# A change to a kernel

A Trainium2 kernel in Tile for eight cores. Each change is traced through the code before it is run; then its result is given, and at the end why.

## The inputs

From the reference program:

~~~python
D_MODEL = 1024
BATCH = 1
SEQ = 512
DEPTH = 2
GRID_W = 64
NA_HEADS = 8
NA_HEAD_DIM = 64
NA_WIN_ROWS = 8
NA_WIN_COLS = 16
NA_WIDTH = NA_HEADS * NA_HEAD_DIM
MLA_HEADS = 8
MLA_Q_RANK = 384
MLA_KV_RANK = 256
MLA_NOPE_DIM = 64
MLA_ROPE_DIM = 32
MLA_V_DIM = 64
MLA_WIDTH = MLA_HEADS * MLA_V_DIM
ROPE_BASE = 10000.0
Q_BLOCK = 128
N_EXPERTS = 16
EC_CAPACITY = 2
EXPERT_FF = 1024
PLE_DIM = 256
RMS_EPS = 1e-6
IN_SPLITS = [NA_WIDTH, NA_WIDTH, NA_WIDTH, MLA_Q_RANK, MLA_KV_RANK, MLA_ROPE_DIM, D_MODEL, D_MODEL]
IN_COLS = sum(IN_SPLITS)
IN_CUTS = [int(c) for c in np.cumsum(IN_SPLITS)[:-1]]
kernel_name = "hybrid_na_mla_ec_moe_encoder"
_drawn_inputs = setup_float32
def setup_float32(seed: int = 0) -> dict:
    key = jax.random.key(0)
    ks = jax.random.split(key, 24)
    def nrm(k, shape, scale):
        return jax.random.normal(k, shape, jnp.float32) * scale
    def gain(k, shape):
        return 1.0 + 0.01 * jax.random.normal(k, shape, jnp.float32)
    L, D = DEPTH, D_MODEL
    return {
        "x": nrm(ks[0], (BATCH, SEQ, D), 1.0),
        "p": nrm(ks[1], (DEPTH, BATCH, SEQ, PLE_DIM), 1.0),
        "norm_mix": gain(ks[2], (L, D)),
        "w_in": nrm(ks[3], (L, D, IN_COLS), D ** -0.5),
        "na_rpb": nrm(ks[4], (L, NA_HEADS, 2 * NA_WIN_ROWS - 1, 2 * NA_WIN_COLS - 1), 0.02),
        "mla_q_norm": gain(ks[5], (L, MLA_Q_RANK)),
        "mla_wq_up": nrm(ks[6], (L, MLA_Q_RANK, MLA_HEADS * (MLA_NOPE_DIM + MLA_ROPE_DIM)), MLA_Q_RANK ** -0.5),
        "mla_kv_norm": gain(ks[7], (L, MLA_KV_RANK)),
        "mla_wkv_up": nrm(ks[8], (L, MLA_KV_RANK, MLA_HEADS * (MLA_NOPE_DIM + MLA_V_DIM)), MLA_KV_RANK ** -0.5),
        "w_na_o": nrm(ks[9], (L, NA_WIDTH, D), NA_WIDTH ** -0.5),
        "w_mla_o": nrm(ks[10], (L, MLA_WIDTH, D), MLA_WIDTH ** -0.5),
        "w_out": nrm(ks[11], (L, D, D), D ** -0.5),
        "norm_moe": gain(ks[12], (L, D)),
        "w_router": nrm(ks[13], (L, D, N_EXPERTS), D ** -0.5),
        "moe_w1": nrm(ks[14], (L, N_EXPERTS, D, EXPERT_FF), D ** -0.5),
        "moe_w3": nrm(ks[15], (L, N_EXPERTS, D, EXPERT_FF), D ** -0.5),
        "moe_w2": nrm(ks[16], (L, N_EXPERTS, EXPERT_FF, D), EXPERT_FF ** -0.5),
        "norm_ple": gain(ks[17], (L, D)),
        "ple_gate_w": nrm(ks[18], (L, D, D), D ** -0.5),
        "ple_w": nrm(ks[19], (L, PLE_DIM, D), PLE_DIM ** -0.5),
        "norm_final": gain(ks[20], (D,)),
    }
def setup_float32(seed=0):
    import zlib
    import numpy as np
    out = dict(_drawn_inputs(seed))
    spreads = {}
    factors = {'norm_mix': 8.0,
     'na_rpb': 8.0,
     'mla_q_norm': 8.0,
     'mla_kv_norm': 8.0,
     'norm_moe': 4.176,
     'norm_ple': 185.445,
     'norm_final': 200.0}
    for name, (base, spread) in spreads.items():
        noise = np.random.default_rng([zlib.crc32(name.encode()), seed]).standard_normal(out[name].shape)
        drawn = base * np.exp(spread * noise) if base else spread * noise
        out[name] = __import__('jax').numpy.asarray(drawn.astype(out[name].dtype))
    for name, factor in factors.items():
        out[name] = (out[name] * factor).astype(out[name].dtype)
    return out
def setup_inputs():
    return {k: jnp.asarray(v).astype(jnp.bfloat16) for k, v in setup_float32(0).items()}
~~~

## The kernel

This version passes the check below. Parts that the changes do not touch are left out, as marked.

~~~python
import numpy as np
import ml_dtypes
import concourse.bass as bass
from concourse import mybir
BF = mybir.dt.bfloat16
F16 = mybir.dt.float16
F32 = mybir.dt.float32
A = mybir.AluOpType
AF = mybir.ActivationFunctionType
AX = mybir.AxisListType
CORES = ("core_a", "core_b", "hbm")
GROUP = [list(range(8))]
NEG = -30000.0
EPS = 1e-6
NT2 = 18
NW = 8
E = mybir.EngineType
def input_shard_spec():
    return {
        "x": (None, CORES, None),
        "p": (None, None, CORES, None),
        "na_rpb": (None, CORES, None, None),
        "moe_w1": (None, CORES, None, None),
        "moe_w3": (None, CORES, None, None),
        "moe_w2": (None, CORES, None, None),
    }
def _win_start(c):
    return int(np.clip(c - 8, 0, 48))
BLK_START = [0, 8, 24, 32]
KIND_OF_BLK = [0, 1, 1, 2]
KIND_DELTA = [0, -8, -16]
# ... lines 32 to 39 left out
    mask = np.zeros((128, 3, 8, 32), np.float32)
    for kind, j in ((0, 0), (1, 1), (2, 3)):
# ... lines 42 to 72 left out
def kernel(tc, ins, outs):
    nc = tc.nc
    tabs = _tables()
    dram = {k: nc.inline_tensor(v, name="tab_" + k) for k, v in tabs.items()}
    pid = nc.sync.partition_id()
    rpb_pad = nc.dram_tensor("rpb_pad", [2, 15, 64], BF, kind="Internal")
    out = outs[0]
    with tc.sbuf_pool(name="const", bufs=1) as cp, tc.sbuf_pool(name="wts", bufs=1) as wp, \
            tc.sbuf_pool(name="work", bufs=1) as sp, tc.psum_pool(name="ps", bufs=8) as pp, \
            tc.manual_schedule(engines={E.PE, E.Activation, E.DVE, E.Pool, E.SP}):
        def psum():
            return pp.tile([128, 512], F32, name="bank", tag="bank")
        def t2(name, shape=(128, 8, 64), dt=F32):
            return sp.tile(list(shape), dt, name=name, tag="t2", bufs=NT2)
        ident = cp.tile([128, 128], F32, name="ident")
        identb = cp.tile([128, 128], BF, name="identb")
        identh = cp.tile([128, 128], F16, name="identh")
        misc = cp.tile([128, 128], F32, name="misc")
        thr = cp.tile([128, 15, 64], BF, name="thr")
        rope = cp.tile([128, 2, 64], F32, name="rope")
        ones = cp.tile([128, 128], F32, name="ones")
        bones = cp.tile([128, 128], F32, name="bones")
        id2 = cp.tile([128, 64], BF, name="id2")
        x_tok = t2("x_tok", (64, 1024), BF)
        p_tok = t2("p_tok", (64, 2, 256), BF)
        grow = cp.tile([66, 128], BF, name="grow")
        g32 = cp.tile([128, 66], F32, name="g32")
        eps2 = cp.tile([64, 2], F32, name="eps2")
        mhalf = cp.tile([64, 2], F32, name="mhalf")
        wrout = cp.tile([128, 2, 8, 16], BF, name="wrout")
        rpbs = cp.tile([15, 2, 64], BF, name="rpbs")
        bias_t = [cp.tile([128, 3, 256], BF, name=f"bias{i}") for i in range(2)]
        gatew = cp.tile([1, 8], F32, name="gatew")
        nc.sync.dma_start(out=x_tok[:], in_=ins["x"][0, :, :])
        nc.scalar.dma_start(out=identb[:], in_=dram["identb"][:, :])
        nc.sync.dma_start(out=grow[0:16, :], in_=ins["norm_mix"].rearrange("l (k p) -> (l k) p", p=128))
        nc.scalar.dma_start(out=grow[16:32, :], in_=ins["norm_moe"].rearrange("l (k p) -> (l k) p", p=128))
        nc.sync.dma_start(out=grow[32:48, :], in_=ins["norm_ple"].rearrange("l (k p) -> (l k) p", p=128))
        nc.scalar.dma_start(out=grow[48:56, :], in_=ins["norm_final"].rearrange("(k p) -> k p", p=128))
        nc.sync.dma_start(out=grow[56:62, :], in_=ins["mla_q_norm"].rearrange("l (k p) -> (l k) p", p=128))
        nc.scalar.dma_start(out=grow[62:66, :], in_=ins["mla_kv_norm"].rearrange("l (k p) -> (l k) p", p=128))
        nc.sync.dma_start(out=ident[:], in_=dram["ident"][:, :])
        nc.vector.memset(ones[:], 1.0)
        nc.scalar.activation(gatew[0:1, 4:8], ones[0:1, 0:4], AF.Exp)
        gate_ins = [None]
        def gated(d):
            if gate_ins[0] is not None:
                tc.add_manual_dep(d.ins, gate_ins[0], mybir.DependencyInfo(mybir.DependencyClass.Sync, mybir.DependencyReason.DATA), reason="pace")
        def wchunk(name, src, tag="w", bufs=NW, shape=(128, 8, 512)):
            t = wp.tile(list(shape), BF, name=name, tag=tag, bufs=bufs)
            gated(nc.sync.dma_start(out=t[:], in_=src))
            return t
        W = [{}, {}]
        def kp(ap):
            return ap.rearrange("(k p) c -> p k c", p=128)
        def load_lat(l):
            w = W[l]
            win = kp(ins["w_in"][l])
            w["lat"] = wp.tile([128, 8, 704], BF, name=f"wlat{l}", tag="wlat", bufs=1)
            gated(nc.sync.dma_start(out=w["lat"][:, :, 0:672], in_=win[:, :, 1536:2208]))
        def load_up(l):
            w = W[l]
            w["qup"] = wchunk(f"wqup{l}", kp(ins["mla_wq_up"][l]), tag="wqup", bufs=1, shape=(128, 3, 768))
            w["kvup"] = wchunk(f"wkvup{l}", kp(ins["mla_wkv_up"][l]), tag="wkvup", bufs=1, shape=(128, 2, 1024))
        def load_heads(l):
            w = W[l]
            win = kp(ins["w_in"][l])
            w["nq"] = wp.tile([128, 8, 192], BF, name=f"wnq{l}", tag="wnq", bufs=1)
            for i, o in enumerate((0, 1024, 512)):
                gated(nc.sync.dma_start(out=w["nq"][:, :, 64 * i:64 * i + 64], in_=win[:, :, bass.ds(pid * 64 + o, 64)]))
            w["g"] = wp.tile([128, 8, 256], BF, name=f"wg{l}", tag="wg", bufs=1)
            for i in range(2):
                gated(nc.sync.dma_start(out=w["g"][:, :, 128 * i:128 * i + 128], in_=win[:, :, bass.ds(pid * 128 + 2208 + 1024 * i, 128)]))
        def load_o(l):
            W[l]["oa"] = wchunk(f"woa{l}", kp(ins["w_na_o"][l]), shape=(128, 4, 1024))
            W[l]["ob"] = wchunk(f"wob{l}", kp(ins["w_mla_o"][l]), shape=(128, 4, 1024))
        def load_out(l):
            wo = kp(ins["w_out"][l])
            W[l]["out"] = [wchunk(f"wout{l}_{i}", wo[:, :, 512 * i:512 * i + 512]) for i in range(2)]
        def load_moe(l, e, names):
            d = W[l].setdefault(f"moe{e}", {})
            for n in names:
                src = kp(ins["moe_" + n][l, e])
                d[n] = [wchunk(f"{n}_{l}_{e}_{i}", src[:, :, 512 * i:512 * i + 512]) for i in range(2)]
        def load_ple(l):
            src = kp(ins["ple_gate_w"][l])
            W[l]["pw"] = wchunk(f"pw{l}", kp(ins["ple_w"][l]), tag="pw", bufs=1, shape=(128, 2, 1024))
            W[l]["pg"] = [wchunk(f"pg{l}_{i}", src[:, :, 512 * i:512 * i + 512]) for i in range(2)]
        nc.vector.memset(rpbs[:], 0.0)
        nc.scalar.dma_start(out=rpbs[:, :, 16:47], in_=ins["na_rpb"][:, 0, :, :].rearrange("l a b -> a l b"))
        load_lat(0)
        load_up(0)
        load_heads(0)
        for b in range(0, 128, 32):
            nc.sync.dma_start(out=rope[b:b + 32, :, :], in_=dram["rope"][bass.ds(pid, 1), :, :, :].rearrange("o d t c -> (o d) t c"))
        gts = []
        mask = t2("mask", (128, 3, 256), BF)
        onehot = [t2(f"onehot{i}", (120, 8, 128), BF) for i in range(2)]
        def load_consts():
            nc.sync.dma_start(out=rpb_pad[:, :, :].rearrange("l a b -> a l b"), in_=rpbs[:])
            gated(nc.sync.dma_start(out=mask[:], in_=dram["mask"][:, :].rearrange("p (a b) -> p a b", a=3)))
            for ch in range(2):
                gated(nc.sync.dma_start(out=onehot[ch][:], in_=dram["onehot"][:, 1024 * ch:1024 * ch + 1024].rearrange("p (b c) -> p b c", b=8)))
            for l in range(2):
                gt = sp.tile([120, 2, 48], BF, name="gt", tag="gt", bufs=2)
                for ch in range(2):
                    src = bass.AP(rpb_pad[:, :, :].tensor, l * 960 + ch * 8, [[64, 15], [1, 8], [1, 48]])
                    nc.sync.dma_start(out=gt[:, ch, :], in_=src)
                gts.append(gt)
            for l in range(2):
                gated(nc.sync.dma_start(out=p_tok[:, l, :], in_=ins["p"][l, 0, :, :]))
            gated(nc.sync.dma_start(out=misc[:], in_=dram["misc"][:, :]))
            for l in range(2):
                gated(nc.sync.dma_start(out=wrout[:, l], in_=ins["w_router"][l].rearrange("(k p) e -> p k e", p=128)))
        nc.vector.memset(mhalf[:], -0.5)
        nc.vector.memset(eps2[:, 0:1], 384.0 * EPS)
# ... lines 189 to 193 left out
        warmsrc = cp.tile([128, 512], BF, name="warmsrc")
        nc.gpsimd.memset(warmsrc[:], 0.0)
        def warm(n):
            ps = psum()
            for _ in range(n):
                nc.tensor.matmul(ps[:], identb[:], warmsrc[:], start=True, stop=True)
        def split(src, shape, name, lo=True, scale=None):
            hi = sp.tile(shape, F16, name=name + "_hi", tag=name + "_hi")
# ... lines 202 to 207 left out
            lw = sp.tile(shape, F16, name=name + "_lo", tag=name + "_lo")
# ... lines 209 to 213 left out
        def col_rstd(reds, eps, name, between=None):
# ... lines 215 to 219 left out
            sm = sp.tile([64, n], F32, name="sm" + name, tag=f"sm{n}", bufs=2)
            if n == 1:
                nc.vector.tensor_scalar(out=sm[:], in0=ps[0:64, 0:1], scalar1=eps, scalar2=None, op0=A.add)
            else:
                nc.vector.tensor_tensor(out=sm[:], in0=ps[0:64, 0:n], in1=eps, op=A.add)
            rsd = sp.tile([64, n], F32, name="rsd" + name, tag=f"rsd{n}", bufs=2)
            nc.gpsimd.tensor_tensor(out=rsd[:], in0=sm[:], in1=mhalf[:, 0:n], op=A.pow)
            dgn = sp.tile([64, n, 64], F32, name="dgn" + name, tag=f"dgn{n}")
            nc.vector.tensor_tensor(out=dgn[:], in0=ident[0:64, 0:64].unsqueeze(1).to_broadcast([64, n, 64]),
                                    in1=rsd[:].unsqueeze(2).to_broadcast([64, n, 64]), op=A.mult)
            if between is not None:
                between()
            nc.tensor.matmul(ps[:, 64:64 + 64 * n], ones[0:64, :], dgn[:].rearrange("p a b -> p (a b)"), start=True, stop=True)
            return ps[:, 64:64 + 64 * n]
        HV = (slice(0, 4), slice(4, 8))
        def rms_apply(xt, gain, lo=True, f32=False):
            sq, xg, h = t2("sq"), t2("xg"), t2("h")
            for v in HV:
                nc.scalar.activation(sq[:, v], xt[:, v], AF.Square)
            nc.gpsimd.tensor_tensor(out=xg[:], in0=xt[:], in1=gain.unsqueeze(2).to_broadcast([128, 8, 64]), op=A.mult)
            rs = col_rstd([[sq[:, k, :] for k in range(8)]], 1024.0 * EPS, "n")
            for v in HV:
                nc.vector.tensor_tensor(out=h[:, v], in0=xg[:, v], in1=rs.unsqueeze(1).to_broadcast([128, 4, 64]), op=A.mult)
            if f32:
                return h
            hi = sp.tile([128, 8, 64], F16, name="h_hi", tag="h_hi")
            for v in HV:
                nc.scalar.copy(hi[:, v], h[:, v])
            if not lo:
                return [hi]
            lw = sp.tile([128, 8, 64], F16, name="h_lo", tag="h_lo")
            for v in HV:
                nc.vector.tensor_sub(lw[:, v], h[:, v], hi[:, v])
            return [hi, lw]
        def accum(ps, pairs):
            n = len(pairs)
            for i, (lt, rt) in enumerate(pairs):
                nc.tensor.matmul(ps, lt, rt, start=(i == 0), stop=(i == n - 1))
        def mark():
            gate_ins[0] = nc.gpsimd.memset(gatew[0:1, 0:1], 0.0).ins.name
        def coll(outs):
            cm = tc.collective(replica_groups=GROUP, shared_outs=outs, sems=len(outs))
            return cm, cm.__enter__()
        def close(cm):
            cm.__exit__(None, None, None)
        xt = sp.tile([128, 8, 64], F32, name="xt0", tag="xt", bufs=2)
        psx = pp.tile([128, 8, 64], BF, name="psx", tag="bank")
        for k in range(8):
            nc.tensor.transpose(psx[:, k, :], x_tok[:, k * 128:(k + 1) * 128], identb[0:64, 0:64])
        nc.vector.tensor_copy(xt[:], psx[:])
        psg = pp.tile([128, 66], BF, name="psg", tag="bank")
        nc.tensor.transpose(psg[:], grow[:], identb[0:66, 0:66])
        nc.vector.tensor_scalar(out=g32[:, 0:56], in0=psg[:, 0:56], scalar1=32.0, scalar2=None, op0=A.mult)
        nc.vector.tensor_scalar(out=g32[:, 56:62], in0=psg[:, 56:62], scalar1=float(np.sqrt(384.0)), scalar2=None, op0=A.mult)
        nc.vector.tensor_scalar(out=g32[:, 62:66], in0=psg[:, 62:66], scalar1=16.0, scalar2=None, op0=A.mult)
        def gain(i, l):
            return g32[:, 16 * i + 8 * l:16 * i + 8 * l + 8]
        def prep_kr(l):
            lat = W[l]["lat"]
            krv = lat[:, :, 640:704].rearrange("p k (r g s d) -> p k r g s d", r=2, g=2, s=2)
            for s in range(2):
                nc.gpsimd.tensor_copy(krv[:, :, 1, :, s, :], krv[:, :, 0, :, 1 - s, :])
        def prep_qr(l):
            w = W[l]
            w["qr"] = sp.tile([128, 3, 8, 32], BF, name=f"wqr{l}", tag="wqr")
            qv = w["qup"][:].rearrange("p k (h c) -> p k h c", h=8)
            for s in range(2):
                for g in range(2):
                    o = 64 + 16 * g + 8 * (1 - s)
                    nc.gpsimd.tensor_copy(w["qr"][:, :, :, 16 * g + 8 * s:16 * g + 8 * s + 8], qv[:, :, :, o:o + 8])
        pT = cp.tile([128, 2, 2, 64], BF, name="pT")
        def late_setup():
            psp = pp.tile([128, 2, 2, 64], BF, name="psp", tag="bank")
            for l in range(2):
                for k in range(2):
                    nc.tensor.transpose(psp[:, l, k, :], p_tok[:, l, k * 128:(k + 1) * 128], identb[0:64, 0:64])
            nc.vector.tensor_copy(pT[:], psp[:])
            nc.vector.memset(thr[:, 0:7, :], -1.2e-38)
            nc.vector.tensor_scalar(out=thr[:, 7, :], in0=misc[:, 64:128], scalar1=-1.2e-38, scalar2=None, op0=A.mult)
            nc.vector.memset(thr[:, 8:15, :], 0.0)
            for l in range(2):
                for kind in range(3):
                    ps = psum()
                    o = 16 + KIND_DELTA[kind]
                    for kr in range(8):
                        accum(ps[:, kr * 32:kr * 32 + 32], [(onehot[ch][:, kr, :], gts[l][:, ch, o:o + 32]) for ch in range(2)])
                    nc.vector.tensor_add(bias_t[l][:, kind, :], ps[:, 0:256], mask[:, kind, :])
        nc.vector.tensor_add(id2[:], identb[:, 0:64], identb[:, 64:128])
        v8 = lambda ap: ap.rearrange("p (h t) -> p h t", h=8)
        for l in range(2):
            w = W[l]
            two = l == 0
            hall = [sp.tile([128, 8, 8, 64], F16, name=f"hall{q}", tag="e8", bufs=4) for q in range(2)]
            recv = sp.tile([128, 2, 8, 64], F32, name="recv", tag="e4", bufs=3)
# ... lines 314 to 321 left out
            else:
                load_moe(1, 0, ("w1",))
            def proj(ps, wt, c0, c1):
                accum(ps, [(wt[:, k, c0:c1], t[:, k, :]) for t in hs for k in range(8)])
            send = sp.tile([128, 8, 2, 64], F32, name="send", tag="e4", bufs=3)
            ps_lat = psum()
# ... lines 328 to 334 left out
            for a, b, o in ((0, 3, 56 + 3 * l), (3, 5, 62 + 2 * l)):
                nc.vector.tensor_tensor(out=lx[:, a:b], in0=ps_lat[:, a * 64:b * 64].rearrange("p (a b) -> p a b", a=b - a),
                                        in1=g32[:, o:o + b - a].unsqueeze(2).to_broadcast([128, b - a, 64]), op=A.mult)
            C, Sn = rope[:, 0:1, :], rope[:, 1:2, :]
            kt = sp.tile([128, 2, 64], F32, name="kt", tag="kt")
            for b, (o, cs_) in enumerate(((64, C), (96, Sn))):
                nc.vector.tensor_tensor(out=kt[64:96, b], in0=ps_kr[o:o + 32, 0:64], in1=cs_[o:o + 32, 0, :], op=A.mult)
            ps_qv, ps_k = psum(), psum()
            def qv(q):
                for k in range(8):
                    nc.tensor.matmul(ps_qv[:], w["nq"][:, k, 0:128], hall[q][:, :, k, :], start=(q == 0 and k == 0), stop=(q == 1 and k == 7))
            def mid():
                if l == 0:
                    prep_qr(0)
                for q in range(2):
                    cc.wait_inc(cc.sems[q], 16, acquire=[hall[q][:]])
                qv(0)
            lrs = col_rstd([[lsq[:, k, :] for k in range(3)], [lsq[:, k, :] for k in range(3, 5)]], eps2[:], "l", between=mid)
# ... lines 353 to 379 left out
            if l == 0:
                load_o(0)
                load_out(0)
                load_moe(0, 0, ("w1",))
            else:
                load_moe(1, 0, ("w3",))
                load_moe(1, 1, ("w1",))
            qv(1)
            for k in range(8):
                for q in range(2):
                    nc.tensor.matmul(ps_k[64 * q:64 * q + 64, :], w["nq"][:, k, 128:192], hall[q][:, :, k, :], start=(k == 0), stop=(k == 7))
            if l == 0:
                late_setup()
# ... lines 393 to 403 left out
            PD = F32 if two else F16
            idp = ident if two else identh
            vn = t2("vn", (128, 8, 64), PD)
            vm = sp.tile([128, 4, 64], PD, name="vm", tag="vm")
# ... lines 408 to 410 left out
            tsend = sp.tile([128, 8, 2, 64], F32, name="tsend", tag="e4", bufs=3)
            trecv = sp.tile([128, 2, 8, 64], F32, name="trecv", tag="e4", bufs=3)
            cm, cc = coll([r2["a"][:], r2["b"][:], trecv[:]])
            ps_gate = {}
            def gate_mm(steps):
                for st in steps:
                    g, q, k = st // 16, (st // 8) % 2, st % 8
                    if st % 16 == 0:
                        ps_gate[g] = psum()
                    nc.tensor.matmul(ps_gate[g][:], w["g"][:, k, 128 * g:128 * g + 128], hall[q][:, :, k, :], start=(st % 16 == 0), stop=(st % 16 == 15))
                    if st % 16 == 15:
                        nc.scalar.activation(tsend[:, :, g, :], v8(ps_gate[g][:]), AF.Tanh, scale=0.5)
            S_ps, P_t, R_d, PT_t = {}, {}, {}, {}
            def att_S(i):
# ... lines 425 to 432 left out
                nm = sp.tile([128, 1], F32, name="nm", tag="nm", bufs=6)
                nc.vector.tensor_reduce(out=nm[:], in_=ps[:, 0:n], op=A.max, axis=AX.X, negate=True)
                pt = t2("P", (128, 512), PD)
                den = sp.tile([128, 1], F32, name="den", tag="den", bufs=6)
                nc.scalar.activation(pt[:, 0:n], ps[:, 0:n], AF.Exp, bias=nm[:], scale=1.0, accum_out=den[:])
                rd = sp.tile([128, 1], F32, name="rd", tag="rd", bufs=6)
                P_t[i], R_d[i] = pt, (rd, den)
            def att_T(i):
                n = 256 if i < 4 else 512
                ps_t = pp.tile([128, 512], PD, name="ps_t", tag="bank")
# ... lines 443 to 454 left out
            def att_PV(i):
                ps_ov = psum()
                if i < 4:
                    accum(ps_ov[:, 0:64], [(PT_t[i][:, c * 128:c * 128 + 128], vn[:, 2 * i + c, :]) for c in range(2)])
                else:
                    accum(ps_ov[:, 0:64], [(PT_t[i][:, c * 128:c * 128 + 128], vm[:, c, :]) for c in range(4)])
                dst = osa[:, i] if i < 4 else osbm[:, i - 4]
                nc.vector.tensor_scalar(out=dst, in0=ps_ov[:, 0:64].unsqueeze(1).to_broadcast([128, 2, 64]), scalar1=R_d[i][0][:], scalar2=None, op0=A.mult)
            s2, osp = {}, {}
            def att_out(n, src):
                ps_ot = psum()
                for j in range(4):
                    nc.tensor.transpose(ps_ot[:, j * 128:j * 128 + 128], src[:, j].rearrange("p a b -> p (a b)"), ident[:])
                s2[n] = t2("send2" + n)
                nc.vector.tensor_copy(s2[n][:].rearrange("p r (j c) -> p r j c", j=4), ps_ot[:].rearrange("p (j r c) -> p r j c", j=4, r=8))
                cc.remote_dma_broadcast_einops(r2[n][:], s2[n][:], remote_sem=cc.sems["ab".index(n)], rearrange="R p S c -> S p R c")
            def o_split(n):
                hi = sp.tile([128, 4, 64], F16, name=f"o{n}_hi", tag=f"o{n}_hi")
                rv = r2[n][:].rearrange("p (a b) c -> p a b c", b=2)
                res = [hi]
                for b in range(2):
                    nc.scalar.copy(hi[64 * b:64 * b + 64], rv[64 * b:64 * b + 64, :, b, :])
                if two:
                    lo = sp.tile([128, 4, 64], F16, name=f"o{n}_lo", tag=f"o{n}_lo")
                    for b in range(2):
                        q_ = slice(64 * b, 64 * b + 64)
                        nc.vector.tensor_sub(lo[q_], rv[q_, :, b, :], hi[q_])
                    res.append(lo)
                return res
# ... lines 484 to 505 left out
            mark()
# ... lines 507 to 510 left out
            rec_h = [sp.tile([128, 8, 512], F16, name=f"rec_h{q}", tag="e8", bufs=4) for q in range(nh)]
            rec_c = sp.tile([128, 8, 1], F32, name="rec_c", tag="rec_c")
            cm, cc = coll([rec_c[:]] + [t[:] for t in rec_h])
            if l == 0:
                load_moe(0, 0, ("w3",))
                load_moe(0, 1, ("w1",))
            else:
                load_moe(1, 1, ("w3",))
            osp["a"] = o_split("a")
            def y_mm(n, ps, half):
                for m in range(4 * half, 4 * half + 4):
                    accum(ps[:, m * 64:m * 64 + 64], [(w["o" + n][:, k, m * 128:m * 128 + 128], t[:, k, :]) for t in osp[n] for k in range(4)])
# ... lines 523 to 528 left out
            ms = [sp.tile([128, 512], F16, name=f"m_{q}", tag=f"m_{q}") for q in range(2 if two else 1)]
# ... lines 530 to 538 left out
            x1 = sp.tile([128, 8, 64], F32, name="x1", tag="xt", bufs=2)
# ... lines 540 to 555 left out
            rm = sp.tile([128, 1], F32, name="rm", tag="rm")
            nc.vector.tensor_reduce(out=rm[:], in_=ps_r[:, 0:16], op=A.max, axis=AX.X, negate=True)
            re = sp.tile([128, 16], F32, name="re", tag="re")
            rsum = sp.tile([128, 1], F32, name="rsum", tag="rsum")
            nc.scalar.activation(re[:], ps_r[:, 0:16], AF.Exp, bias=rm[:], scale=1.0, accum_out=rsum[:])
            rr = sp.tile([128, 1], F32, name="rr", tag="rr")
# ... lines 562 to 571 left out
            ac = sp.tile([128, 8, 1], F32, name="ac", tag="ac")
# ... lines 573 to 584 left out
            if l == 0:
                load_moe(0, 1, ("w3",))
                load_moe(0, 0, ("w2",))
                load_moe(0, 1, ("w2",))
                load_ple(0)
                load_lat(1)
                load_up(1)
                load_heads(1)
            else:
                load_moe(1, 0, ("w2",))
                load_moe(1, 1, ("w2",))
                load_ple(1)
            warm(6)
            r4 = [sp.tile([128, 8, nh, 4, 64], F16, name=f"r4{i}", tag="e8", bufs=4) for i in range(2)]
            cm, cc = coll([t[:] for t in r4])
# ... lines 600 to 606 left out
            rank = sp.tile([128, 8], F32, name="rank", tag="rank")
            junk = sp.tile([128, 8, 64], BF, name="junk", tag="junk")
            disp = t2("disp", (128, 8, 2, 64), F16)
            ps_g = [psum(), psum()]
            rk = sp.tile([128, 4, 2, 2], F32, name="rk", tag="rk")
            def disp_e(g, e):
                for r in range(2):
                    eng = nc.vector if e else nc.gpsimd
                    eng.tensor_scalar(out=disp[:, 2 * g + r, e, :], in0=misc[:, 0:64], scalar1=rk[:, g, e, r:r + 1], scalar2=None, op0=A.is_equal)
            def gather(g):
                for r in (2 * g, 2 * g + 1):
                    for q in range(nh):
                        for k in range(4):
                            for b in (0, 64):
                                nc.tensor.matmul(ps_g[b // 64][:, k * 128:k * 128 + 128], rec_h[q][b:b + 64, r, k * 128:k * 128 + 128],
                                                 disp[b:b + 64, r].rearrange("p a b -> p (a b)"), start=(r == 0 and q == 0 and k == 0), stop=(r == 7 and q == nh - 1 and k == 3))
            for g in range(5):
                if g < 4:
                    for r in (2 * g, 2 * g + 1):
                        nc.vector.scalar_tensor_tensor(out=junk[:], in0=rowb, scalar=rec_c[:, r, :], in1=thr[:, 7 - r:15 - r, :],
                                                       op0=A.subtract, op1=A.is_gt, accum_out=rank[:, r:r + 1])
                    ps_rk = psum()
                    for e in range(2):
                        sel = ident[:, 64 * e:64 * e + 64]
                        for b in (0, 64):
                            nc.tensor.matmul(ps_rk[b:b + 64, 2 * e:2 * e + 2], sel, rank[:, 2 * g:2 * g + 2], start=True, stop=True)
                    nc.scalar.copy(rk[:, g].rearrange("p a b -> p (a b)"), ps_rk[:, 0:4])
                    disp_e(g, 0)
                if g:
                    disp_e(g - 1, 1)
                    gather(g - 1)
            xs = [t2(f"xs{q}", (128, 8, 128), F16) for q in range(nh)]
# ... lines 639 to 644 left out
            ps_c = pp.tile([128, 8, 64], F16, name="ps_c", tag="bank")
            for r in range(8):
                nc.tensor.transpose(ps_c[:, r, :], disp[0:64, r].rearrange("p a b -> p (a b)"), identh[0:64, 0:64])
            comb = sp.tile([128, 512], F16, name="comb", tag="comb")
            nc.scalar.copy(comb[:], ps_c[:].rearrange("p a b -> p (a b)"))
            val = sp.tile([128, 1], F32, name="val", tag="val")
# ... lines 651 to 653 left out
            for e in range(2):
# ... lines 655 to 664 left out
                gq = [sp.tile([128, 512], F16, name=f"g{e}_{q}", tag=(("h_hi", "h_lo"), ("m_0", "m_1"))[e][q]) for q in range(nh)]
# ... lines 666 to 668 left out
                    nc.vector.scalar_tensor_tensor(out=th[:, c], in0=th[:, c], scalar=1.0, in1=pb["w1"][:, c], op0=A.add, op1=A.mult)
# ... lines 670 to 682 left out
                            nc.tensor.matmul(ps_z[n][64 * e:64 * e + 64, :], gs[e][q][:, k * 64:k * 64 + 64], w[f"moe{e}"]["w2"][n][:, k, :],
                                             start=(part == 0 and i == 0), stop=(part == 1 and i == len(ksteps[1]) - 1))
            ys = [t2(f"ys{q}", (128, 1024), F16) for q in range(nh)]
            s4 = [sp.tile([128, 8, nh, 4, 64], F16, name=f"s4{i}", tag="e8", bufs=4) for i in range(2)]
            x2 = sp.tile([128, 8, 64], F32, name="x2", tag="xt", bufs=2)
# ... lines 688 to 710 left out
            if l == 0:
                load_o(1)
                load_out(1)
            ps_pw = psum()
            for m in range(8):
                accum(ps_pw[:, m * 64:m * 64 + 64], [(w["pw"][:, k, m * 128:m * 128 + 128], pT[:, l, k, :]) for k in range(2)])
            warm(6)
            for i in range(2):
                ps = psum()
                accum(ps[:, 0:256], [(identh[:], r4[i][:, r, q].rearrange("p m c -> p (m c)")) for r in range(8) for q in range(nh)])
                nc.vector.tensor_tensor(out=x2[:, 4 * i:4 * i + 4], in0=x1[:, 4 * i:4 * i + 4], in1=ps[:, 0:256].rearrange("p (m c) -> p m c", m=4), op=A.add)
# ... lines 722 to 726 left out
            x3 = sp.tile([128, 8, 64], F32, name="x3", tag="xt", bufs=2)
# ... lines 728 to 736 left out
        every = [sp.tile([64, 8, 512], BF, name=f"every{n}", tag="e8", bufs=4) for n in range(2)]
        cm, cc = coll([t[:] for t in every])
        sq, xg = t2("sq"), t2("xg")
        for v in HV:
            nc.scalar.activation(sq[:, v], xt[:, v], AF.Square)
            nc.gpsimd.tensor_tensor(out=xg[:, v], in0=xt[:, v], in1=g32[:, 48:56][:, v].unsqueeze(2).to_broadcast([128, 4, 64]), op=A.mult)
        ps = psum()
        for k in range(8):
            nc.tensor.matmul(ps[0:64, 0:1], sq[:, k, :], ones[:, 0:1], start=(k == 0), stop=(k == 7))
        sm = sp.tile([64, 1], F32, name="smf", tag="sm1", bufs=2)
        nc.vector.tensor_scalar(out=sm[:], in0=ps[0:64, 0:1], scalar1=1024.0 * EPS, scalar2=None, op0=A.add)
        rsd = sp.tile([64, 1], F32, name="rsdf", tag="rsd1", bufs=2)
# ... lines 749 to 766 left out
~~~

## The check

Each version is built for the chip and then run in the instruction-level simulator with its race detector on. The run must end, and the outputs must be finite and agree with the reference within bounds. A version can fail by a data race, a semaphore race, a deadlock, NaN or inf, wrong values, a read of memory that it has not written, or a refusal by the build. The simulator fills memory that was never written with NaN and refuses most reads of bytes that still belong to an earlier tile. Tile gives a tile its slot at its first write; tiles of one tag take their slots in the order in which the code first writes them, while other ready work may be reordered; a deadlock over slots is found when the kernel is built.

## Change 1, to the kernel above

~~~diff
--- before.py
+++ after.py
@@ -95,7 +95,8 @@
         id2 = cp.tile([128, 64], BF, name="id2")
         x_tok = t2("x_tok", (64, 1024), BF)
         p_tok = t2("p_tok", (64, 2, 256), BF)
-        grow = cp.tile([66, 128], BF, name="grow")
+        grow = t2("grow", (40, 128), BF)
+        grow0 = t2("grow0", (26, 128), BF)
         g32 = cp.tile([128, 66], F32, name="g32")
         eps2 = cp.tile([64, 2], F32, name="eps2")
         mhalf = cp.tile([64, 2], F32, name="mhalf")
@@ -105,13 +106,10 @@
         gatew = cp.tile([1, 8], F32, name="gatew")
         nc.sync.dma_start(out=x_tok[:], in_=ins["x"][0, :, :])
         nc.scalar.dma_start(out=identb[:], in_=dram["identb"][:, :])
-        nc.sync.dma_start(out=grow[0:16, :], in_=ins["norm_mix"].rearrange("l (k p) -> (l k) p", p=128))
-        nc.scalar.dma_start(out=grow[16:32, :], in_=ins["norm_moe"].rearrange("l (k p) -> (l k) p", p=128))
-        nc.sync.dma_start(out=grow[32:48, :], in_=ins["norm_ple"].rearrange("l (k p) -> (l k) p", p=128))
-        nc.scalar.dma_start(out=grow[48:56, :], in_=ins["norm_final"].rearrange("(k p) -> k p", p=128))
-        nc.sync.dma_start(out=grow[56:62, :], in_=ins["mla_q_norm"].rearrange("l (k p) -> (l k) p", p=128))
-        nc.scalar.dma_start(out=grow[62:66, :], in_=ins["mla_kv_norm"].rearrange("l (k p) -> (l k) p", p=128))
-        nc.sync.dma_start(out=ident[:], in_=dram["ident"][:, :])
+        nc.sync.dma_start(out=grow0[0:16, :], in_=ins["norm_mix"].rearrange("l (k p) -> (l k) p", p=128))
+        nc.scalar.dma_start(out=grow0[16:22, :], in_=ins["mla_q_norm"].rearrange("l (k p) -> (l k) p", p=128))
+        nc.scalar.dma_start(out=grow0[22:26, :], in_=ins["mla_kv_norm"].rearrange("l (k p) -> (l k) p", p=128))
+        nc.scalar.dma_start(out=ident[:], in_=dram["ident"][:, :])
         nc.vector.memset(ones[:], 1.0)
         nc.scalar.activation(gatew[0:1, 4:8], ones[0:1, 0:4], AF.Exp)
         gate_ins = [None]
@@ -132,17 +130,20 @@
             gated(nc.sync.dma_start(out=w["lat"][:, :, 0:672], in_=win[:, :, 1536:2208]))
         def load_up(l):
             w = W[l]
-            w["qup"] = wchunk(f"wqup{l}", kp(ins["mla_wq_up"][l]), tag="wqup", bufs=1, shape=(128, 3, 768))
-            w["kvup"] = wchunk(f"wkvup{l}", kp(ins["mla_wkv_up"][l]), tag="wkvup", bufs=1, shape=(128, 2, 1024))
-        def load_heads(l):
-            w = W[l]
+            up = wp.tile([128, 4352], BF, name=f"wup{l}", tag="wup", bufs=1)
+            w["qup"] = up[:, 0:2304].rearrange("p (k c) -> p k c", k=3)
+            w["kvup"] = up[:, 2304:4352].rearrange("p (k c) -> p k c", k=2)
+            gated(nc.sync.dma_start(out=w["qup"], in_=kp(ins["mla_wq_up"][l])))
+            gated(nc.sync.dma_start(out=w["kvup"], in_=kp(ins["mla_wkv_up"][l])))
+        def load_nq(l):
             win = kp(ins["w_in"][l])
-            w["nq"] = wp.tile([128, 8, 192], BF, name=f"wnq{l}", tag="wnq", bufs=1)
+            W[l]["h"] = wp.tile([128, 8, 512], BF, name=f"wh{l}", tag="wh", bufs=1)
             for i, o in enumerate((0, 1024, 512)):
-                gated(nc.sync.dma_start(out=w["nq"][:, :, 64 * i:64 * i + 64], in_=win[:, :, bass.ds(pid * 64 + o, 64)]))
-            w["g"] = wp.tile([128, 8, 256], BF, name=f"wg{l}", tag="wg", bufs=1)
+                gated(nc.sync.dma_start(out=W[l]["h"][:, :, 64 * i:64 * i + 64], in_=win[:, :, bass.ds(pid * 64 + o, 64)]))
+        def load_g(l):
+            win = kp(ins["w_in"][l])
             for i in range(2):
-                gated(nc.sync.dma_start(out=w["g"][:, :, 128 * i:128 * i + 128], in_=win[:, :, bass.ds(pid * 128 + 2208 + 1024 * i, 128)]))
+                gated(nc.sync.dma_start(out=W[l]["h"][:, :, 192 + 128 * i:320 + 128 * i], in_=win[:, :, bass.ds(pid * 128 + 2208 + 1024 * i, 128)]))
         def load_o(l):
             W[l]["oa"] = wchunk(f"woa{l}", kp(ins["w_na_o"][l]), shape=(128, 4, 1024))
             W[l]["ob"] = wchunk(f"wob{l}", kp(ins["w_mla_o"][l]), shape=(128, 4, 1024))
@@ -154,36 +155,50 @@
             for n in names:
                 src = kp(ins["moe_" + n][l, e])
                 d[n] = [wchunk(f"{n}_{l}_{e}_{i}", src[:, :, 512 * i:512 * i + 512]) for i in range(2)]
+        def load_w2(l):
+            for e, i in ((0, 0), (1, 0), (0, 1), (1, 1)):
+                src = kp(ins["moe_w2"][l, e])
+                tag, bufs = {(0, 0): ("wlat", 1), (1, 0): ("wup", 1), (0, 1): ("wh", 1)}.get((e, i), ("w", NW))
+                W[l][f"moe{e}"].setdefault("w2", []).append(wchunk(f"w2_{l}_{e}_{i}", src[:, :, 512 * i:512 * i + 512], tag=tag, bufs=bufs))
         def load_ple(l):
+            W[l]["pw"] = []
+            for k in range(2):
+                t = t2(f"pw{l}_{k}", (128, 1024), BF)
+                gated(nc.sync.dma_start(out=t[:], in_=ins["ple_w"][l, 128 * k:128 * k + 128, :]))
+                W[l]["pw"].append(t)
             src = kp(ins["ple_gate_w"][l])
-            W[l]["pw"] = wchunk(f"pw{l}", kp(ins["ple_w"][l]), tag="pw", bufs=1, shape=(128, 2, 1024))
             W[l]["pg"] = [wchunk(f"pg{l}_{i}", src[:, :, 512 * i:512 * i + 512]) for i in range(2)]
         nc.vector.memset(rpbs[:], 0.0)
-        nc.scalar.dma_start(out=rpbs[:, :, 16:47], in_=ins["na_rpb"][:, 0, :, :].rearrange("l a b -> a l b"))
         load_lat(0)
-        load_up(0)
-        load_heads(0)
+        nc.sync.dma_start(out=rpbs[:, :, 16:47], in_=ins["na_rpb"][:, 0, :, :].rearrange("l a b -> a l b"))
+        load_nq(0)
         for b in range(0, 128, 32):
             nc.sync.dma_start(out=rope[b:b + 32, :, :], in_=dram["rope"][bass.ds(pid, 1), :, :, :].rearrange("o d t c -> (o d) t c"))
+        load_up(0)
+        nc.sync.dma_start(out=rpb_pad[:, :, :].rearrange("l a b -> a l b"), in_=rpbs[:])
         gts = []
         mask = t2("mask", (128, 3, 256), BF)
         onehot = [t2(f"onehot{i}", (120, 8, 128), BF) for i in range(2)]
         def load_consts():
-            nc.sync.dma_start(out=rpb_pad[:, :, :].rearrange("l a b -> a l b"), in_=rpbs[:])
-            gated(nc.sync.dma_start(out=mask[:], in_=dram["mask"][:, :].rearrange("p (a b) -> p a b", a=3)))
             for ch in range(2):
                 gated(nc.sync.dma_start(out=onehot[ch][:], in_=dram["onehot"][:, 1024 * ch:1024 * ch + 1024].rearrange("p (b c) -> p b c", b=8)))
             for l in range(2):
                 gt = sp.tile([120, 2, 48], BF, name="gt", tag="gt", bufs=2)
                 for ch in range(2):
                     src = bass.AP(rpb_pad[:, :, :].tensor, l * 960 + ch * 8, [[64, 15], [1, 8], [1, 48]])
-                    nc.sync.dma_start(out=gt[:, ch, :], in_=src)
+                    gated(nc.sync.dma_start(out=gt[:, ch, :], in_=src))
                 gts.append(gt)
+                if l == 0:
+                    gated(nc.sync.dma_start(out=mask[:], in_=dram["mask"][:, :].rearrange("p (a b) -> p a b", a=3)))
+                    load_g(0)
             for l in range(2):
                 gated(nc.sync.dma_start(out=p_tok[:, l, :], in_=ins["p"][l, 0, :, :]))
             gated(nc.sync.dma_start(out=misc[:], in_=dram["misc"][:, :]))
             for l in range(2):
                 gated(nc.sync.dma_start(out=wrout[:, l], in_=ins["w_router"][l].rearrange("(k p) e -> p k e", p=128)))
+            gated(nc.sync.dma_start(out=grow[0:16, :], in_=ins["norm_moe"].rearrange("l (k p) -> (l k) p", p=128)))
+            gated(nc.sync.dma_start(out=grow[16:32, :], in_=ins["norm_ple"].rearrange("l (k p) -> (l k) p", p=128)))
+            gated(nc.sync.dma_start(out=grow[32:40, :], in_=ins["norm_final"].rearrange("(k p) -> k p", p=128)))
         nc.vector.memset(mhalf[:], -0.5)
         nc.vector.memset(eps2[:, 0:1], 384.0 * EPS)
         nc.vector.memset(eps2[:, 1:2], 256.0 * EPS)
@@ -224,12 +239,14 @@
                 nc.vector.tensor_tensor(out=sm[:], in0=ps[0:64, 0:n], in1=eps, op=A.add)
             rsd = sp.tile([64, n], F32, name="rsd" + name, tag=f"rsd{n}", bufs=2)
             nc.gpsimd.tensor_tensor(out=rsd[:], in0=sm[:], in1=mhalf[:, 0:n], op=A.pow)
-            dgn = sp.tile([64, n, 64], F32, name="dgn" + name, tag=f"dgn{n}")
-            nc.vector.tensor_tensor(out=dgn[:], in0=ident[0:64, 0:64].unsqueeze(1).to_broadcast([64, n, 64]),
-                                    in1=rsd[:].unsqueeze(2).to_broadcast([64, n, 64]), op=A.mult)
             if between is not None:
                 between()
-            nc.tensor.matmul(ps[:, 64:64 + 64 * n], ones[0:64, :], dgn[:].rearrange("p a b -> p (a b)"), start=True, stop=True)
+            else:
+                warm(3)
+            for i in range(n):
+                nc.tensor.matmul(ps[:, 64 + 64 * i:128 + 64 * i], rsd[:, i:i + 1].to_broadcast([64, 128]), ident[0:64, 0:64], start=True, stop=True)
+            if between is None:
+                warm(2)
             return ps[:, 64:64 + 64 * n]
         HV = (slice(0, 4), slice(4, 8))
         def rms_apply(xt, gain, lo=True, f32=False):
@@ -262,18 +279,19 @@
             return cm, cm.__enter__()
         def close(cm):
             cm.__exit__(None, None, None)
+        warm(4)
         xt = sp.tile([128, 8, 64], F32, name="xt0", tag="xt", bufs=2)
         psx = pp.tile([128, 8, 64], BF, name="psx", tag="bank")
         for k in range(8):
             nc.tensor.transpose(psx[:, k, :], x_tok[:, k * 128:(k + 1) * 128], identb[0:64, 0:64])
         nc.vector.tensor_copy(xt[:], psx[:])
-        psg = pp.tile([128, 66], BF, name="psg", tag="bank")
-        nc.tensor.transpose(psg[:], grow[:], identb[0:66, 0:66])
-        nc.vector.tensor_scalar(out=g32[:, 0:56], in0=psg[:, 0:56], scalar1=32.0, scalar2=None, op0=A.mult)
-        nc.vector.tensor_scalar(out=g32[:, 56:62], in0=psg[:, 56:62], scalar1=float(np.sqrt(384.0)), scalar2=None, op0=A.mult)
-        nc.vector.tensor_scalar(out=g32[:, 62:66], in0=psg[:, 62:66], scalar1=16.0, scalar2=None, op0=A.mult)
+        psg = pp.tile([128, 26], BF, name="psg", tag="bank")
+        nc.tensor.transpose(psg[:], grow0[:], identb[0:26, 0:26])
+        for a, b, sc in ((0, 16, 32.0), (16, 22, float(np.sqrt(384.0))), (22, 26, 16.0)):
+            nc.vector.tensor_scalar(out=g32[:, a:b], in0=psg[:, a:b], scalar1=sc, scalar2=None, op0=A.mult)
         def gain(i, l):
-            return g32[:, 16 * i + 8 * l:16 * i + 8 * l + 8]
+            o = (0, 26, 42, 58)[i] + 8 * l
+            return g32[:, o:o + 8]
         def prep_kr(l):
             lat = W[l]["lat"]
             krv = lat[:, :, 640:704].rearrange("p k (r g s d) -> p k r g s d", r=2, g=2, s=2)
@@ -282,28 +300,32 @@
         def prep_qr(l):
             w = W[l]
             w["qr"] = sp.tile([128, 3, 8, 32], BF, name=f"wqr{l}", tag="wqr")
-            qv = w["qup"][:].rearrange("p k (h c) -> p k h c", h=8)
+            qv = w["qup"].rearrange("p k (h c) -> p k h c", h=8)
             for s in range(2):
                 for g in range(2):
                     o = 64 + 16 * g + 8 * (1 - s)
                     nc.gpsimd.tensor_copy(w["qr"][:, :, :, 16 * g + 8 * s:16 * g + 8 * s + 8], qv[:, :, :, o:o + 8])
         pT = cp.tile([128, 2, 2, 64], BF, name="pT")
+        def bias_setup(l):
+            for kind in range(3):
+                ps = psum()
+                o = 16 + KIND_DELTA[kind]
+                for kr in range(8):
+                    accum(ps[:, kr * 32:kr * 32 + 32], [(onehot[ch][:, kr, :], gts[l][:, ch, o:o + 32]) for ch in range(2)])
+                nc.vector.tensor_add(bias_t[l][:, kind, :], ps[:, 0:256], mask[:, kind, :])
         def late_setup():
+            psg = pp.tile([128, 40], BF, name="psg", tag="bank")
+            nc.tensor.transpose(psg[:], grow[:], identb[0:40, 0:40])
+            nc.vector.tensor_scalar(out=g32[:, 26:66], in0=psg[:], scalar1=32.0, scalar2=None, op0=A.mult)
             psp = pp.tile([128, 2, 2, 64], BF, name="psp", tag="bank")
             for l in range(2):
                 for k in range(2):
                     nc.tensor.transpose(psp[:, l, k, :], p_tok[:, l, k * 128:(k + 1) * 128], identb[0:64, 0:64])
             nc.vector.tensor_copy(pT[:], psp[:])
-            nc.vector.memset(thr[:, 0:7, :], -1.2e-38)
             nc.vector.tensor_scalar(out=thr[:, 7, :], in0=misc[:, 64:128], scalar1=-1.2e-38, scalar2=None, op0=A.mult)
-            nc.vector.memset(thr[:, 8:15, :], 0.0)
-            for l in range(2):
-                for kind in range(3):
-                    ps = psum()
-                    o = 16 + KIND_DELTA[kind]
-                    for kr in range(8):
-                        accum(ps[:, kr * 32:kr * 32 + 32], [(onehot[ch][:, kr, :], gts[l][:, ch, o:o + 32]) for ch in range(2)])
-                    nc.vector.tensor_add(bias_t[l][:, kind, :], ps[:, 0:256], mask[:, kind, :])
+            bias_setup(1)
+        nc.vector.memset(thr[:, 0:7, :], -1.2e-38)
+        nc.vector.memset(thr[:, 8:15, :], 0.0)
         nc.vector.tensor_add(id2[:], identb[:, 0:64], identb[:, 64:128])
         v8 = lambda ap: ap.rearrange("p (h t) -> p h t", h=8)
         for l in range(2):
@@ -320,7 +342,7 @@
                 load_consts()
                 prep_kr(0)
             else:
-                load_moe(1, 0, ("w1",))
+                load_o(1)
             def proj(ps, wt, c0, c1):
                 accum(ps, [(wt[:, k, c0:c1], t[:, k, :]) for t in hs for k in range(8)])
             send = sp.tile([128, 8, 2, 64], F32, name="send", tag="e4", bufs=3)
@@ -332,7 +354,7 @@
             lsq = t2("lsq", (128, 5, 64))
             nc.scalar.activation(lsq[:].rearrange("p a b -> p (a b)"), ps_lat[:, 0:320], AF.Square)
             lx = t2("lx", (128, 5, 64))
-            for a, b, o in ((0, 3, 56 + 3 * l), (3, 5, 62 + 2 * l)):
+            for a, b, o in ((0, 3, 16 + 3 * l), (3, 5, 22 + 2 * l)):
                 nc.vector.tensor_tensor(out=lx[:, a:b], in0=ps_lat[:, a * 64:b * 64].rearrange("p (a b) -> p a b", a=b - a),
                                         in1=g32[:, o:o + b - a].unsqueeze(2).to_broadcast([128, b - a, 64]), op=A.mult)
             C, Sn = rope[:, 0:1, :], rope[:, 1:2, :]
@@ -342,7 +364,7 @@
             ps_qv, ps_k = psum(), psum()
             def qv(q):
                 for k in range(8):
-                    nc.tensor.matmul(ps_qv[:], w["nq"][:, k, 0:128], hall[q][:, :, k, :], start=(q == 0 and k == 0), stop=(q == 1 and k == 7))
+                    nc.tensor.matmul(ps_qv[:], w["h"][:, k, 0:128], hall[q][:, :, k, :], start=(q == 0 and k == 0), stop=(q == 1 and k == 7))
             def mid():
                 if l == 0:
                     prep_qr(0)
@@ -382,14 +404,14 @@
                 load_out(0)
                 load_moe(0, 0, ("w1",))
             else:
-                load_moe(1, 0, ("w3",))
-                load_moe(1, 1, ("w1",))
+                load_out(1)
+                load_moe(1, 0, ("w1", "w3"))
+            if l == 0:
+                bias_setup(0)
             qv(1)
             for k in range(8):
                 for q in range(2):
-                    nc.tensor.matmul(ps_k[64 * q:64 * q + 64, :], w["nq"][:, k, 128:192], hall[q][:, :, k, :], start=(k == 0), stop=(k == 7))
-            if l == 0:
-                late_setup()
+                    nc.tensor.matmul(ps_k[64 * q:64 * q + 64, :], w["h"][:, k, 128:192], hall[q][:, :, k, :], start=(k == 0), stop=(k == 7))
             qn = t2("qn", (64, 4, 8, 16))
             qm = t2("qm", (96, 4, 8, 16))
             vb = [t2(f"vb{i}", (128, 2, 8, 32)) for i in range(2)]
@@ -417,7 +439,7 @@
                     g, q, k = st // 16, (st // 8) % 2, st % 8
                     if st % 16 == 0:
                         ps_gate[g] = psum()
-                    nc.tensor.matmul(ps_gate[g][:], w["g"][:, k, 128 * g:128 * g + 128], hall[q][:, :, k, :], start=(st % 16 == 0), stop=(st % 16 == 15))
+                    nc.tensor.matmul(ps_gate[g][:], w["h"][:, k, 192 + 128 * g:320 + 128 * g], hall[q][:, :, k, :], start=(st % 16 == 0), stop=(st % 16 == 15))
                     if st % 16 == 15:
                         nc.scalar.activation(tsend[:, :, g, :], v8(ps_gate[g][:]), AF.Tanh, scale=0.5)
             S_ps, P_t, R_d, PT_t = {}, {}, {}, {}
@@ -503,6 +525,8 @@
                     cc.remote_dma_broadcast_einops(trecv[:], tsend[:], remote_sem=cc.sems[2], rearrange="R p S g c -> S p g R c")
             att_PV(7)
             att_out("b", osbm)
+            if l == 0:
+                late_setup()
             mark()
             for i, t in ((0, r2["a"]), (2, trecv), (1, r2["b"])):
                 cc.wait_inc(cc.sems[i], 16, acquire=[t[:]])
@@ -515,7 +539,7 @@
                 load_moe(0, 0, ("w3",))
                 load_moe(0, 1, ("w1",))
             else:
-                load_moe(1, 1, ("w3",))
+                load_moe(1, 1, ("w1",))
             osp["a"] = o_split("a")
             def y_mm(n, ps, half):
                 for m in range(4 * half, 4 * half + 4):
@@ -584,15 +608,11 @@
             close(cm)
             if l == 0:
                 load_moe(0, 1, ("w3",))
-                load_moe(0, 0, ("w2",))
-                load_moe(0, 1, ("w2",))
+                load_w2(0)
                 load_ple(0)
-                load_lat(1)
-                load_up(1)
-                load_heads(1)
             else:
-                load_moe(1, 0, ("w2",))
-                load_moe(1, 1, ("w2",))
+                load_moe(1, 1, ("w3",))
+                load_w2(1)
                 load_ple(1)
             warm(6)
             r4 = [sp.tile([128, 8, nh, 4, 64], F16, name=f"r4{i}", tag="e8", bufs=4) for i in range(2)]
@@ -621,10 +641,13 @@
                                 nc.tensor.matmul(ps_g[b // 64][:, k * 128:k * 128 + 128], rec_h[q][b:b + 64, r, k * 128:k * 128 + 128],
                                                  disp[b:b + 64, r].rearrange("p a b -> p (a b)"), start=(r == 0 and q == 0 and k == 0), stop=(r == 7 and q == nh - 1 and k == 3))
             for g in range(5):
-                if g < 4:
-                    for r in (2 * g, 2 * g + 1):
+                for r in (2 * g, 2 * g + 1):
+                    if g < 4:
                         nc.vector.scalar_tensor_tensor(out=junk[:], in0=rowb, scalar=rec_c[:, r, :], in1=thr[:, 7 - r:15 - r, :],
                                                        op0=A.subtract, op1=A.is_gt, accum_out=rank[:, r:r + 1])
+                    if g and r % 2 == 0:
+                        disp_e(g - 1, 1)
+                if g < 4:
                     ps_rk = psum()
                     for e in range(2):
                         sel = ident[:, 64 * e:64 * e + 64]
@@ -633,8 +656,9 @@
                     nc.scalar.copy(rk[:, g].rearrange("p a b -> p (a b)"), ps_rk[:, 0:4])
                     disp_e(g, 0)
                 if g:
-                    disp_e(g - 1, 1)
                     gather(g - 1)
+                else:
+                    warm(5)
             xs = [t2(f"xs{q}", (128, 8, 128), F16) for q in range(nh)]
             pg_ = [ps_g[hb][:].rearrange("p (k s) -> p k s", k=4) for hb in range(2)]
             nc.scalar.copy(xs[0][:, 0:4, :], pg_[0])
@@ -709,11 +733,13 @@
                 cc.wait_inc(cc.sems[i], 16, acquire=[r4[i][:]])
             close(cm)
             if l == 0:
-                load_o(1)
-                load_out(1)
+                load_lat(1)
+                load_nq(1)
+                load_up(1)
+                load_g(1)
             ps_pw = psum()
             for m in range(8):
-                accum(ps_pw[:, m * 64:m * 64 + 64], [(w["pw"][:, k, m * 128:m * 128 + 128], pT[:, l, k, :]) for k in range(2)])
+                accum(ps_pw[:, m * 64:m * 64 + 64], [(w["pw"][k][:, m * 128:m * 128 + 128], pT[:, l, k, :]) for k in range(2)])
             warm(6)
             for i in range(2):
                 ps = psum()
@@ -739,7 +765,7 @@
         sq, xg = t2("sq"), t2("xg")
         for v in HV:
             nc.scalar.activation(sq[:, v], xt[:, v], AF.Square)
-            nc.gpsimd.tensor_tensor(out=xg[:, v], in0=xt[:, v], in1=g32[:, 48:56][:, v].unsqueeze(2).to_broadcast([128, 4, 64]), op=A.mult)
+            nc.gpsimd.tensor_tensor(out=xg[:, v], in0=xt[:, v], in1=gain(3, 0)[:, v].unsqueeze(2).to_broadcast([128, 4, 64]), op=A.mult)
         ps = psum()
         for k in range(8):
             nc.tensor.matmul(ps[0:64, 0:1], sq[:, k, :], ones[:, 0:1], start=(k == 0), stop=(k == 7))
~~~

### Trace

1. The hunks in order.
- `grow` is now a t2 tile (40 rows) and `grow0` a t2 tile (26 rows). Gain loads are regrouped, and `ident` moves to the scalar queue.
- `load_up` uses one tile, tag "wup" (4352 columns). `load_nq`/`load_g` share one tile "h", tag "wh" (8 x 512).
- `load_w2` spreads w2 over tags wlat, wup, wh and w. `load_ple` puts pw in two t2 tiles.
- The DMA order changes for rpbs, rpb_pad, mask, onehot, gt and grow.
- `col_rstd` drops `dgn`, uses a broadcast stationary operand and adds `warm` calls. `warm(4)` comes before xt0.
- g32 columns are renumbered, and `gain` gets an offset table.
- `bias_setup` is split from `late_setup`, which moves after `att_out("b", osbm)`.
- Layer 1 loads are reordered. `load_lat/nq/up/g(1)` and `load_o/load_out(1)` move.
- In the rank loop `disp_e(g-1, 1)` moves up and `warm(5)` is added at g = 0. pw readers index a list, and the final gain is `gain(3, 0)`.

2. g32 columns. `grow0` rows 0-15 norm_mix, 16-21 q, 22-25 kv give g32 0:16, 16:22, 22:26, with scales 32, sqrt(384), 16. Readers use `16 + 3 * l` and `22 + 2 * l`: layer 1 reads 19:22 and 24:26. Late columns: norm_moe 26:42, norm_ple 42:58, norm_final 58:66. `gain(1,1)` starts at 34, `gain(2,1)` at 50, `gain(3,0)` at 58. All match.

3. Are late columns written before they are read? `late_setup` follows `att_out("b")` in layer 0. The MoE norm, `pT` and `thr[:, 7]` are used after that in the printed code. `bias_t[0]` is made by `bias_setup(0)` ahead of `qv(1)` and attention; `bias_t[1]` serves only layer 1. The memsets of thr rows 0-6 and 8-14 stand before the loop. No unwritten read results.

4. `col_rstd` algebra. The stationary operand is `rsd[:, i:i + 1].to_broadcast([64, 128])`, the moving one `ident[0:64, 0:64]`. Output [m, t] = sum over p of rsd[p] * ident[p, t] = rsd[t] on all 128 rows. Both are fp32 in SBUF, with K = 64. For n = 2 the outputs are columns 64:128 and 128:192. The second start clears the bank's bits, not its data, by the Trainium skill's PSUM page. Nothing accumulates afterwards in those columns, so the values stand.

5. `warm` writes its own bank from identb and warmsrc, both written earlier in the code. Its tile has no reader and is released after its matmuls. In the rank loop, ps_g holds two banks and ps_rk one, and `warm(5)` adds one for a short time. The bank behind `rowb` is created in left-out lines, so the full count cannot be formed, but no printed line exhausts eight.

6. `disp_e(g-1, 1)` now runs between two rank operations on Vector. At g = 1 it reads rk[:, 0], written at g = 0. At g = 4 it runs once, at r = 8, since r = 9 fails `r % 2 == 0`, and reads rk[:, 3]. `gather(g-1)` follows in every trip from g = 1 on. The order is sound.

7. Space in bytes per partition. wup 8704 replaces 4608 + 4096, no change. wh 8192 replaces 3072 + 4096, +1024. pw loses 4096. The constant `grow` and both dgn tags also go. pw tiles of 1024 bf16 are 2048 bytes, equal to a t2 slot. The total falls.

8. w2 in borrowed tags. Each chunk is 4096 elements per partition; wlat has 5632, wup 4352, wh 4096. Lists: e = 0 receives i = 0, then 1; e = 1 likewise. wlat0, wup0 and wh0 have their last readers in the projections and gates, before the MoE. `load_lat(1)` and the rest come after the w2 matmuls. This closes by the order of their readers.

9. DRAM `rpb_pad`. It is written on sync from rpbs after the memset and the rpbs load; the gt loads read it later through its own tensor. Tracked tile and DRAM accesses order these. `load_g(0)` writes columns 192:448 of the same "h" tile, created in `load_nq(0)`; `gate_mm` reads them later.

10. The w tag in layer 0, with eight slots and in code order: oa 1, ob 2, out 3-4, w1 of e0 5-6, w3 of e0 7-8, w1 of e1 9-10, w3 of e1 11-12, then `w2_0_1_1` 13. Tiles 9-12 take the slots freed by oa, ob, out0, out1, whose readers stand before or near the router. What frees a slot for tile 13? The remaining holders are w1/w3 of both experts, all read only in the expert computation. So `w2_0_1_1` cannot get a slot until expert matmuls with w1 finish. In the earlier kernel SP also stalled at its 13th w tile; does anything new stand behind it?

11. It does. `load_ple(0)` follows `load_w2(0)` and begins with `t = t2(f"pw{l}_{k}", (128, 1024), BF)` and its `nc.sync.dma_start`. SP is listed in `tc.manual_schedule(engines=...)`, so this DMA stays behind the `w2_0_1_1` DMA. Before the change pw had its own tag "pw", with no other client waiting on it.

12. The t2 tag after pw in code order: `disp = t2("disp", ...)`, then `xs`, later `ys`. Tiles of one tag are first written in code order. So the first write of disp must come after the first writes of pw0_0 and pw0_1. `gather` reads disp and fills ps_g; `xs` is copied from ps_g; the expert matmuls with w1 need xs.

13. The ring: `w2_0_1_1` needs a release of an expert w1/w3 slot; that needs the expert matmuls; these need xs and disp; disp must follow pw0_0 in tag t2; pw0_0 is behind `w2_0_1_1` on SP. Could a free t2 slot break it? No: the link from pw to disp is the order of first writes, not the number of slots. Could `w2_0_1_1` find a free w slot early? It would need five releases among the first twelve w tiles, and only oa, ob, out0, out1 have readers before the experts.

14. Layer 1 has the same count: oa, ob, out x 2, w1 and w3 of e0 make 8, then w1 and w3 of e1 make 12, then w2 13th. The same ring would appear there.

15. A second slot pressure: mask, onehot x 2, p_tok and grow now hold five of eighteen t2 slots through layer 0's attention. qn, qm, vb x 2, vn, P, PT and send2 share the rest. Some allocations are left out, so this stays a possibility only.

16. Weighing. Arithmetic, column maps, write coverage and space hold. The cycle of step 13 rests on printed lines and the order rule for first writes in a tag, and does not depend on timing. It would be found when the slots are assigned at build, before any simulated value. The forecast is a deadlock.

Verdict before the run: it deadlocks (chance of passing: 27 in 100).

### Result

The version deadlocked.

~~~text
concourse.bass_interp.DeadlockException: Deadlock detected!
Tile w2_0_1_1_1353 (needed by I-1354, InstDMACopy from kernel.py::121) is waiting for a slot of tag 'w' of pool 'wts' (bufs=8); all of that tag's slots are held by w1_0_0_0_519, w1_0_0_1_521, w1_0_1_0_943, w1_0_1_1_945, w3_0_0_0_939, w3_0_0_1_941, w3_0_1_0_1343, w3_0_1_1_1345.
If the tiles on a line above must be live at the same time, raise bufs= for their tag or give some of them another tag.
Core 0, ins I-1356, InstDMACopy from kernel.py::167 deadlocked waiting for instruction I-1354, InstDMACopy from kernel.py::121 to start in instruction I-1356
Core 0, ins I-1358, InstDMACopy from kernel.py::167 deadlocked waiting for instruction I-1356, InstDMACopy from kernel.py::167 to start in instruction I-1358
Core 0, ins I-1360, InstDMACopy from kernel.py::121 deadlocked waiting for instruction I-1354, InstDMACopy from kernel.py::121 to start in instruction I-1360
Core 0, ins I-1360, InstDMACopy from kernel.py::121 deadlocked waiting for instruction I-1358, InstDMACopy from kernel.py::167 to start in instruction I-1360
Core 0, ins I-1362, InstDMACopy from kernel.py::121 deadlocked waiting for instruction I-1360, InstDMACopy from kernel.py::121 to start in instruction I-1362
Core 0, ins I-1375, InstTensorTensor from kernel.py::622 deadlocked waiting for instruction I-1358, InstDMACopy from kernel.py::167 to start in instruction I-1375
Core 0, ins I-1377, InstMatmult from kernel.py::624 deadlocked waiting for instruction I-1375, InstTensorTensor from kernel.py::622 to complete in instruction I-1377
Core 0, ins I-1379, InstMatmult from kernel.py::214 deadlocked waiting for instruction I-1377, InstMatmult from kernel.py::624 to start in instruction I-1379
Core 0, ins I-1380, InstMatmult from kernel.py::214 deadlocked waiting for instruction I-1377, InstMatmult from kernel.py::624 to start in instruction I-1380
[cut]
~~~

## Trying a fix

Steps 10 to 13 found it: `w2_0_1_1` lacks a 'w' slot and I-1356 and I-1358 are the pw writes behind I-1354. I-1375 (likely another t2 write) waits on I-1358. Both layers need pw issued before `load_w2`, keeping its t2 storage.

~~~diff
--- before.py
+++ after.py
@@ -161,5 +161,5 @@
                 tag, bufs = {(0, 0): ("wlat", 1), (1, 0): ("wup", 1), (0, 1): ("wh", 1)}.get((e, i), ("w", NW))
                 W[l][f"moe{e}"].setdefault("w2", []).append(wchunk(f"w2_{l}_{e}_{i}", src[:, :, 512 * i:512 * i + 512], tag=tag, bufs=bufs))
-        def load_ple(l):
+        def load_pw(l):
             W[l]["pw"] = []
             for k in range(2):
@@ -167,4 +167,5 @@
                 gated(nc.sync.dma_start(out=t[:], in_=ins["ple_w"][l, 128 * k:128 * k + 128, :]))
                 W[l]["pw"].append(t)
+        def load_ple(l):
             src = kp(ins["ple_gate_w"][l])
             W[l]["pg"] = [wchunk(f"pg{l}_{i}", src[:, :, 512 * i:512 * i + 512]) for i in range(2)]
@@ -609,8 +610,10 @@
             if l == 0:
                 load_moe(0, 1, ("w3",))
+                load_pw(0)
                 load_w2(0)
                 load_ple(0)
             else:
                 load_moe(1, 1, ("w3",))
+                load_pw(1)
                 load_w2(1)
                 load_ple(1)
~~~

Both pw writes now precede the blocked `w2_0_1_1` DMA on SP, so later t2 tiles can be written and the experts can release w1. Of the loads, only gate and next-layer weights remain behind it. The pw tiles still hold two of eighteen t2 slots, and no space is added. A second fault could lie in the parts never simulated: the broadcast stationary operand, the left-out readers of t2, or layer 1. The printed lines show none, so a pass is likely. Chance of passing: 82 in 100.

The patched version passed the check.

The run confirms that with both pw writes ahead of the `load_w2` DMAs the build completes and the check passes in both layers; the patched version was not run on a chip. The patch cures the fault for the check. It gives up only the old SP order: the w2 loads now queue behind pw's wait for t2 slots. By the same reasoning, giving pw its own tag again would also break the ring, at 4096 bytes per partition; that version was not run.

## Why change 1 failed

The deciding rule stands under "The check": tiles of one tag are first written in code order. A pw write held on SP therefore holds every later t2 tile, whether or not a t2 slot is free. Before the change pw had a tag of its own, so SP could stall at its 13th "w" tile without holding any tile that the expert matmuls with w1 and w3 need before they can free their slots. Of the loads, only w2, which is read after them, and later weights waited there.

On a chip. The build stops while the instructions are being ordered, so no program exists and nothing reaches a chip.

The trace in hindsight. The forecast of the trace was right. Steps 10 to 13 decided it, and their counts hold.

Step 12 is incomplete: it starts the t2 tiles after pw at `disp`, but the first compute instruction that the message shows waiting is a TensorTensor from left-out lines before `rank`, likely an earlier t2 write. `disp` comes later in tag order, so the ring still stands.

Step 14's second ring in layer 1 was never shown alone. The patched version puts pw first in both layers, so its pass does not tell whether layer 1 needed it. Step 15's t2 pressure is settled by that pass, as the patched version keeps those tiles. Step 8's claim on last readers and step 5's bank count rested partly on left-out lines. Step 3 says that the MoE norm is used later "in the printed code", but its call stands in left-out lines; only the uses of `pT` and `thr` are printed. Step 16 says that the cycle rests on printed lines, but the expert matmuls that read w1, w3 and `xs` stand in left-out lines, so that link was inferred; the message confirms that w1 and w3 hold all eight slots.

To carry over. When a load moves to a tag shared with compute tiles, check what precedes it on its in-order queue. If a DMA there waits for slots that only later compute can free, and that compute needs a tile that comes after the moved load in the shared tag, the tag's first-write order closes a ring.
